# A change to a kernel

A Trainium2 kernel in raw Bass. Each change is traced through the code before it is run; then its result is given, and at the end why.

## The inputs

From the reference program:

~~~python
D_MODEL = 1024
BATCH = 1
SEQ = 256
DEPTH = 2
HEAD_DIM = 64
N_HEADS = D_MODEL // HEAD_DIM
D_MIX = N_HEADS * HEAD_DIM
H_A = N_HEADS // 2
H_B = N_HEADS - H_A
H_C = N_HEADS // 2
H_D = N_HEADS - H_C
D_FF = 256 * ((8 * D_MODEL + 3 * 256 - 1) // (3 * 256))
FFN_RES_WEIGHT = 0.5
Q_BLOCK = 128
MOBA_BLOCK = 256
MOBA_TOPK = 3
MOBA_Q_BLOCK = 64
DILATED_BRANCHES = ((128, 1), (512, 4), (2048, 16))
ROPE_THETA = 10000.0
RMS_EPS = 1e-6
N_EVEN = (DEPTH + 1) // 2
N_ODD = DEPTH // 2
DEPTH_2 = 1
NORM_EPS = 1e-6
PLE_DIM = 256
RW_HEADS = 8
RW_HEAD_DIM = 64
RW_WIDTH = RW_HEADS * RW_HEAD_DIM
RW_DECAY_LORA = 64
RW_ICLR_LORA = 64
RW_GATE_LORA = 128
RW_GN_EPS = 64e-5
RW_COLS = 3 * RW_WIDTH + 2 * RW_DECAY_LORA + 2 * RW_ICLR_LORA + RW_GATE_LORA
MLA_HEADS = 8
MLA_NOPE_DIM = 64
MLA_ROPE_DIM = 32
MLA_V_DIM = 64
MLA_QK_DIM = MLA_NOPE_DIM + MLA_ROPE_DIM
MLA_Q_RANK = 256
MLA_KV_RANK = 128
MLA_COLS = MLA_Q_RANK + MLA_KV_RANK + MLA_ROPE_DIM
N_BRANCHES = 2
def setup_inputs(seed=0):
    out = dict(first_inputs(seed))
    for name, value in second_inputs(seed + 1).items():
        if name != "x":
            out[name + "_2"] = value
    return out
def setup_inputs(seed=0):
    import zlib
    import numpy as np
    out = dict(_drawn_inputs(seed))
    spreads = {}
    factors = {'norm_ffn1': 2.891,
     'g_q_b': 7.936,
     'g_k_b': 8.0,
     'b_f': 3.716,
     'g_q_c': 6.557,
     'g_k_c': 6.888,
     'g_q_d': 8.0,
     'g_k_d': 8.0,
     'norm_ffn2': 3.442,
     'rw_w2_2': 64.0,
     'rw_a0_2': 3.967,
     'rw_k_k_2': 28.072,
     'rw_k_a_2': 8.646,
     'rw_gn_w_2': 26.584,
     'rw_gn_b_2': 64.0,
     'mla_g_qa_2': 8.0,
     'mla_g_kva_2': 5.497,
     'g_ple_2': 63.96,
     'rw_r_k_2': 5.367,
     'g_ffn_2': 8.0,
     'peer_u_2': 2.873}
    for name, (base, spread) in spreads.items():
        noise = np.random.default_rng([zlib.crc32(name.encode()), seed]).standard_normal(out[name].shape)
        drawn = base * np.exp(spread * noise) if base else spread * noise
        out[name] = __import__('jax').numpy.asarray(drawn.astype(out[name].dtype))
    for name, factor in factors.items():
        out[name] = (out[name] * factor).astype(out[name].dtype)
    return out
~~~

## The kernel

This version passes the check below. Parts that the changes do not touch are left out, as marked.

~~~python
from contextlib import ExitStack
import concourse.bass as bass
import numpy as np
from concourse import mybir
F32 = mybir.dt.float32
U32 = mybir.dt.uint32
F32R = mybir.dt.float32r
I32 = mybir.dt.int32
ACT = mybir.ActivationFunctionType
ALU = mybir.AluOpType
AX = mybir.AxisListType
P = 128
T = 256
D = 1024
KC = D // P
HD = 64
DFF = 2816
GROUPS = DFF // 256
CHUNKS = DFF // P
# ... lines 20 to 36 left out
CON = {}
# ... lines 38 to 47 left out
def constants():
# ... lines 49 to 67 left out
    put("cos", np.tile(np.cos(ang).T, (4, 1)))
    put("sin", np.tile(np.sin(ang).T, (4, 1)))
    turn = np.zeros((P, P))
# ... lines 71 to 75 left out
    turn = np.zeros((P, 32))
# ... lines 77 to 98 left out
    for name, at in VEC.items():
# ... lines 100 to 107 left out
def build(nc, A, out, stop=99):
    ctx = ExitStack()
    with ctx:
        sb = lambda name, shape, dt=F32: ctx.enter_context(nc.sbuf_tensor(name + "_sb", shape, dt))
        sem = lambda name: ctx.enter_context(nc.semaphore(name))
        xT = sb("xT", [P, KC, T])
        xn_at = nc.sbuf_base
        xn = sb("xn", [P, KC, T])
        sq_at = nc.sbuf_base
        sq = sb("sq", [P, KC, T])
        RING = 6
        ring = sb("ring", [P, RING, 2048])
# ... lines 120 to 125 left out
        small = sb("small", [P, 256])
        ARENA = 28416
        arena_at = nc.sbuf_base
        arena = sb("arena", [P, ARENA])
        bank = [ctx.enter_context(nc.psum_tensor(f"bank{b}", [P, 512], F32)) for b in range(8)]
        def view(at, *shape, dt=None):
            n = int(np.prod(shape))
            assert at + n <= ARENA
            v = arena[:, at : at + n]
            if dt is not None:
                v = v.bitcast(dt)
            names = "abcde"[: len(shape)]
            if len(shape) == 1:
                return v
            return v.rearrange(f"p ({' '.join(names)}) -> p {' '.join(names)}", **{n_: s for n_, s in zip(names[1:], shape[1:])})
        C = lambda name, w, off=0: con[:, CON[name] + off : CON[name] + off + w]
# ... lines 142 to 145 left out
        slot_loaded = [sem(f"slot{i}_loaded") for i in range(RING)]
        slot_free = sem("slot_free")
        sq_ready, ssq_ready, std_ready, xn_ready = sem("sq_ready"), sem("ssq_ready"), sem("std_ready"), sem("xn_ready")
# ... lines 149 to 154 left out
        def S(name):
            if name not in named:
                named[name] = sem(name)
            return named[name]
        SCALE = {0: 0.125, 1: 0.125, 2: 96.0 ** -0.5}
        fast = lambda name, shape, at_: nc.alloc_sbuf_tensor_at(name + "_sb", shape, F32R, offset=at_)
        hi_ready, split_ready, pair_used = sem("hi_ready"), sem("split_ready"), sem("pair_used")
        xh_ready, hraw_ready, hh_ready = sem("xh_ready"), sem("hraw_ready"), sem("hh_ready")
# ... lines 163 to 174 stand in the diff
        def place(kind, g):
            if kind == "down":
                return 3 * g + 4 if g < GROUPS - 1 else FFN_SLOTS - 1
            return (max(3 * g - 1, 0)) + (kind == "up")
        fill_of, fills = {}, [0] * 8
        def plan(label, b):
            fills[b] += 1
            assert label not in fill_of, label
            fill_of[label] = (b, fills[b])
        def fill_begin(pe, label):
            b, n = fill_of[label]
            if n > 1:
                pe.wait_ge(free[b], n - 1)
            return bank[b]
        def fill_end(ins, label):
            ins.then_inc(full[fill_of[label][0]], 1)
        def take(eng, label):
            b, n = fill_of[label]
            eng.wait_ge(full[b], n)
            return bank[b]
        def give(ins, label):
            ins.then_inc(free[fill_of[label][0]], 1)
        def emptied(eng, label):
            b, n = fill_of[label]
            eng.wait_ge(free[b], n)
# ... lines 200 to 202 left out
            def link(self, eng, ins):
                ins.then_inc(self.s, 1)
                self.n += 1
                eng.wait_ge(self.s, self.n)
        at = {}
# ... lines 208 to 216 left out
        at["br"] = k; k += 4
        at["wo", 2] = k; k += 4
# ... lines 219 to 228 stand in the diff
        ffn_w = [
            (A["ffn1_w_gate"][0], A["ffn1_w_up"][0], A["ffn1_w_down"][0]),
# ... lines 231 to 236 left out
        rows = lambda w: w.rearrange("(k p) n -> p k n", p=P)
        QK = view(0, 16, T)
# ... lines 239 to 280 stand in the diff
                        plan(("z", l, t), 4 + t % 2)
                    if t >= 2 and t % 2 == 0:
                        plan(("o", l, (t - 2) // 2), (t - 2) // 2 % 4)
                plan_soft(l, 8, 4)
            else:
                plan_soft(l, 16, 0)
# ... lines 287 to 299 stand in the diff
        YR = view(8960, 4, T)
        U0 = view(9984, 15, T + 2)
        CQ = view(13856, 2, T)
        CKV = view(14368, T)
        KR = view(14624, T)
        CQN = view(14880, 2, T)
        CKVN = view(15392, T)
        QM = view(15648, 8, T)
        KM = view(17696, 8, T)
# ... lines 309 to 316 stand in the diff
        ANG2 = view(26656, T)
        POS = view(26912, T, dt=I32)
# ... lines 319 to 335 left out
        TNTT = [view(UNIT + 2048 * u + 1536, 2, 2, P) for u in range(4)]
# ... lines 337 to 472 left out
        def _(sp):
            def fetch(k, dst, src, i=0, wait=True):
                if wait and k >= RING:
                    who, n = freed(k - RING)
                    sp.wait_ge(who, n + RING * i)
                sp.dma_start(dst, src).then_inc(slot_loaded[k % RING], 16)
            def ffn(f):
                gate, up, down = ffn_w[f]
                def part(kind, g, i=0):
                    k = at["ffn", f] + place(kind, g)
                    n0 = i * 512 + g * 256
# ... lines 484 to 500 left out
            def square(k0, w, n):
                for s in range(n):
                    fetch(k0 + s, slot(k0 + s, KC, 256), rows(w)[:, :, s * 256 : (s + 1) * 256])
            sp.wait_ge(loaded_x, 16)
# ... lines 505 to 511 stand in the diff
                if stop <= 3 * l + 2: return
            w2 = A["w_in_2"][0]
            cols = [(256 * s, 256 * s + 256) for s in range(9)] + [(2304, 2336)]
# ... lines 515 to 533 left out
        def _(pe):
            owed = [0]
            owed_pairs = [0]
            def mm(dst, lhsT, rhs, start, stop_, loose=False):
                return pe.matmul(dst, lhsT, rhs, start=start, stop=stop_, skip_group_check=loose)
            def mm3(dst, w_hi, w_lo, x_hi, x_lo, start, stop_, loose=False):
                first = mm(dst, w_hi, x_hi, start, False, loose)
                mm(dst, w_lo, x_hi, False, False, loose)
                return first, mm(dst, w_hi, x_lo, False, stop_, loose)
            def release(ins):
                assert not (owed[0] and owed_pairs[0])
                for n, who in ((owed, slot_free), (owed_pairs, pair_used)):
                    if n[0]:
                        ins.then_inc(who, n[0])
                        n[0] = 0
            def have(k, i=0):
                pe.wait_ge(slot_loaded[k % RING], 16 * (k // RING + 1) + 16 * i)
            def norm(n):
                dst = fill_begin(pe, ("ssq", n))
                for k in range(KC):
                    if k % 2 == 0:
                        pe.wait_ge(sq_ready, 4 * n + k // 2 + 1)
                    ins = mm(dst[:, 0:T], C("ones", P), sq[:, k, :], k == 0, k == KC - 1)
                    if k == 0:
# ... lines 558 to 564 stand in the diff
                        pe.wait_ge(hraw_ready, base + c - 1 + 4 * i)
                    for j, kind in enumerate(("gate", "up")):
                        if s == 0:
                            pe.wait_ge(split_ready, base_s + place(kind, g) + 1 + 6 * i)
                        hi = whi(kind, g).rearrange("p (k n) -> p k n", k=KC)
                        lo = wlo(kind, g).rearrange("p (k n) -> p k n", k=KC)
                        cols = slice(s * P, (s + 1) * P)
                        for kk in range(KC):
                            if c == 0 and j == 0:
                                pe.wait_ge(xn_ready, KC * n + kk + 1)
                            _, ins = mm3(b[:, j * T : (j + 1) * T], hi[:, kk, cols], lo[:, kk, cols],
                                         xh[:, kk, :], xl[:, kk, :], kk == 0, kk == KC - 1)
                        if s == 1 and j == 0:
                            ins.then_inc(pair_used, 1)
# ... lines 579 to 581 left out
                def down(c, i):
                    g = c // 2
                    if c % 2 == 0:
                        pe.wait_ge(split_ready, base_s + place("down", g) + 1 + 6 * i)
                    pe.wait_ge(h_ready, base + c + 1 + 4 * i)
                    hi = whi("down", g).rearrange("p (k n) -> p k n", k=2)[:, c % 2, :]
                    lo = wlo("down", g).rearrange("p (k n) -> p k n", k=2)[:, c % 2, :]
                    for m in range(KC):
                        cols = slice(m * P, (m + 1) * P)
                        first, ins = mm3(bank[m // 2][:, (m % 2) * T : (m % 2 + 1) * T], hi[:, cols], lo[:, cols],
# ... lines 592 to 613 left out
            def out_product(l, n_wait, src):
                for m in range(KC):
# ... lines 616 to 619 left out
                    for kk in range(KC):
# ... lines 621 to 624 left out
                        if kk == 0:
                            release(ins)
                    if m % 2:
                        fill_end(ins, ("y", l, m // 2))
# ... lines 629 to 635 stand in the diff
                            for qb in range(2):
                                ins = mm(b[:, qb * T : (qb + 1) * T], q_of(t)[:, qb * P : (qb + 1) * P], k_of(t), True, True)
                        else:
                            for a, w, qb in ((0, P, 0), (P, T, 1)):
                                ext = extra is not None and extra(t)
                                ins = mm(b[:, a : a + w], q_of(t)[:, qb * P : (qb + 1) * P], k_of(t)[:, 0:w], True, not ext)
# ... lines 642 to 658 stand in the diff
                        ptb = (PT2 if both else PT)[u % 2]
                        o = b[(u % 2) * HD : (u % 2 + 1) * HD, 0:T]
                        mm(o, v_of(u, 0), ptb[:, 0:T], True, False)
# ... lines 662 to 668 left out
            def stick():
                for t in range(8 + 2):
# ... lines 671 to 683 left out
                    if t >= 2:
# ... lines 685 to 690 left out
                        ins = mm(o[:, P:T], VT[:, 1, u * HD : (u + 1) * HD], PT[u % 2][:, T : T + P], False, True)
                        if u % 2:
                            fill_end(ins, pair)
# ... lines 694 to 737 stand in the diff
                if l == 0:
                    stick()
                else:
                    pe.wait_ge(S("hn_ready"), 12)
                    pe.wait_ge(S("forget_ready"), 32)
                pe.wait_ge(S("rope_ready"), 4 * (l + 1))
# ... lines 744 to 749 left out
            def second_in():
                for s in range(10):
# ... lines 752 to 755 left out
                    for half in range(1 if s == 9 else 2):
                        m = 2 * s + half
                        b = fill_begin(pe, ("u", m))
                        for kk in range(KC):
                            if m == 0:
                                pe.wait_ge(xn_ready, KC * 6 + kk + 1)
# ... lines 762 to 781 left out
            def latent():
# ... lines 783 to 808 left out
                for j in range(5):
                    b = fill_begin(pe, ("mrot", j))
                    if j < 4:
                        emptied(pe, ("mq", 2 * j))
                        emptied(pe, ("mq", 2 * j + 1))
                        src = QM[64:96, 2 * j : 2 * j + 2, :].rearrange("p a b -> p (a b)")
                    else:
                        emptied(pe, ("u", 18))
                        src = KR[64:96, :]
# ... lines 818 to 827 left out
            def recurrence():
# ... lines 829 to 847 left out
                for j in range(4):
                    c, half = j // 2, j % 2
# ... lines 850 to 870 left out
                for w, (d, c) in enumerate(WAVES):
# ... lines 872 to 929 left out
                    if w < 2:
                        for u in range(4):
                            b = fill_begin(pe, ("ST", w, u))
                            for e in range(2):
                                ps = slice(64 * e, 64 * e + 64)
                                cols = slice(u * P + e * HD, u * P + (e + 1) * HD)
# ... lines 936 to 938 left out
                for name in ("gmean", "gvar"):
                    for j in range(2):
# ... lines 941 to 946 left out
                        src = YR if name == "gmean" else sq
# ... lines 948 to 1055 left out
        def _(act):
            chain = Chain(act_done)
            act.dma_start(xT[:, :, :], rows(A["xT"])).then_inc(loaded_x, 16)
# ... lines 1059 to 1062 left out
            act.wait_ge(loaded_v, 16)
            def high(f, kind, g, i=0):
# ... lines 1065 to 1075 stand in the diff
                    high(f, "gate", 0)
                    high(f, "up", 0)
                act.preload_act_table(ACT.Sqrt)
                for m in range(4):
                    residual_done(act, n, [m])
# ... lines 1081 to 1089 stand in the diff
                if f == 0:
                    high(f, "gate", 0)
# ... lines 1092 to 1094 left out
                if f == 0:
                    act.dma_start(con[:, NFIRST:NCON], A["con"][:, NFIRST:NCON]).then_inc(S("masks_loaded"), 16)
                    act.dma_start(WF, rows(A["w_in_cd"][0])[:, :, 3 * D : 3 * D + 8]).then_inc(S("wf_loaded"), 16)
                    act.dma_start(small[0:8, 40:41], A["b_f"].rearrange("a n -> n a")).then_inc(S("bf_loaded"), 16)
                act.preload_act_table(ACT.Silu)
                def chunk(c, i=0):
                    act.wait_ge(gu_ready, base + c + 1 + 4 * i)
                    act.activation(sgate[:, c % 2, :], bank[4 + c % 2][:, 0:T], ACT.Silu).then_inc(silu_ready, 1)
                    act.wait_ge(hraw_ready, base + c + 1 + 4 * i)
                    act.activation(HH[:, c % 2, :], hT[:, c % 2, :], ACT.Copy).then_inc(hh_ready, 1)
# ... lines 1105 to 1110 left out
                        chunk(c, i)
                for c in range(CHUNKS - 3, CHUNKS):
# ... lines 1113 to 1152 stand in the diff
                    act.wait_ge(S("bf_loaded"), 16)
                    chain.link(act, act.activation(FG[0:8, 0, :], b[0:8, 0:T], ACT.Abs, bias=small[0:8, 40:41]))
                    chain.link(act, act.activation(FG[0:8, 0, :], FG[0:8, 0, :], ACT.Exp, scale=-1.0))
                    act.activation(FG[0:8, 0, :], FG[0:8, 0, :], ACT.Ln, bias=C("one", 1)[0:8, :]).then_inc(S("fln_ready"), 1)
                else:
                    for t in range(8 + 1):
                        if t < 8:
# ... lines 1160 to 1164 left out
                            act.activation(zl, zl, ACT.Ln, bias=C("one", 1)).then_inc(S("ln_ready"), 1)
# ... lines 1166 to 1170 left out
            def second_in():
# ... lines 1172 to 1176 left out
                for m in range(19):
                    b = take(act, ("u", m))[:, 0:T]
                    if m < 15:
                        dst = U0[:, m, 1 : T + 1]
                    elif m < 17:
                        dst = CQ[:, m - 15, :]
                    elif m == 17:
                        dst = CKV
                    else:
                        dst, b = KR[64:96, :], b[64:96, :]
# ... lines 1187 to 1309 left out
            act.dma_start(PIN, rows(A["pT"])).then_inc(S("p_loaded"), 16)
# ... lines 1311 to 1313 left out
        def _(dve):
            chain = Chain(dve_done)
            link = lambda ins: chain.link(dve, ins)
            dve.wait_ge(loaded_x, 16)
            dve.wait_ge(loaded_c, 16)
# ... lines 1319 to 1340 stand in the diff
            def ffn(f):
                base = CHUNKS * f
# ... lines 1343 to 1347 left out
                def chunk(c, i=0):
                    dve.wait_ge(silu_ready, base + c + 1 + 4 * i)
                    if base + c >= 2:
                        dve.wait_ge(h_ready, base + c - 1 + 4 * i)
                    dve.tensor_tensor(hT[:, c % 2, :], sgate[:, c % 2, :], bank[4 + c % 2][:, T : 2 * T],
                                      ALU.mult).then_inc(hraw_ready, 1)
                    dve.wait_ge(hh_ready, base + c + 1 + 4 * i)
                    dve.tensor_tensor(HL[:, c % 2, :], hT[:, c % 2, :], HH[:, c % 2, :], ALU.subtract).then_inc(h_ready, 1)
# ... lines 1356 to 1364 left out
                for m in range(4):
                    dve.wait_ge(y_ready, 4 * f + m + 1)
                    xs = xT[:, 2 * m : 2 * m + 2, :].rearrange("p a b -> p (a b)")
                    dve.scalar_tensor_tensor(out=xs, in0=bank[m][:, :], scalar=0.5, in1=xs, op0=ALU.mult,
                                             op1=ALU.add).then_inc(x_ready, 1)
            def residual(label, done=True):
                for m in range(4):
                    b = take(dve, (*label, m))
                    xs = xT[:, 2 * m : 2 * m + 2, :].rearrange("p a b -> p (a b)")
                    give(dve.tensor_tensor(xs, xs, b[:, :], ALU.add), (*label, m))
            def mix_out(l, pair, dst):
                b = take(dve, ("o", l, pair))
# ... lines 1377 to 1387 stand in the diff
                            mask = mask_of(t)
                            dve.tensor_tensor_reduce(sm[t % 2][:, 0:P], b[:, 0:P], mask[:, 0:P], 1.0, -3.0e38,
                                                     ALU.add, ALU.max, mx[:, 0:1])
# ... lines 1391 to 1397 stand in the diff
                        if both:
# ... lines 1399 to 1424 stand in the diff
                    dve.wait_ge(S("fln_ready"), 1)
                    give(dve.tensor_scalar(FG[0:8, 1, :], b[0:8, 0:T], small[0:8, 40:41], 0.0, ALU.add, ALU.min), ("forget", 1))
                    emptied(dve, ("forget", 1))
                    link(dve.tensor_tensor(FG[0:8, 2, :], FG[0:8, 1, :], FG[0:8, 0, :], ALU.subtract))
                    link(dve.memset(FG[0:8, 1, :], 1.0))
# ... lines 1430 to 1450 stand in the diff
                            dve.wait_ge(S("abs_ready"), t + 1)
                            z, r, zl = bank[4 + t % 2][:, 0:384], ZR[t % 2][:, 0:384], ZL[t % 2][:, 0:384]
                            link(dve.tensor_scalar(r, z, 0.0, 0.125, ALU.max, ALU.mult))
                            dve.wait_ge(S("ln_ready"), t + 1)
                            dve.tensor_tensor(zl, zl, r, ALU.add).then_inc(S("softplus_ready"), 1)
# ... lines 1456 to 1461 left out
            def second_in():
# ... lines 1463 to 1465 left out
                for g in range(3):
# ... lines 1467 to 1472 left out
                    for m in range(5 * g, 5 * g + 5):
                        dve.scalar_tensor_tensor(out=US[:, m, :], in0=US[:, m, :], scalar=V("rw_mu_2", m),
                                                 in1=U0[:, m, 1 : T + 1], op0=ALU.mult, op1=ALU.add).then_inc(S("shifted"), 1)
# ... lines 1476 to 1865 left out
    take = lambda name: np.ascontiguousarray(np.asarray(inputs[name]))
# ... lines 1867 to 1887 left out
~~~

## The check

Each version is built for the chip and then run in the instruction-level simulator with its race detector on. The run must end, and the outputs must be finite and agree with the reference within bounds. A version can fail by a data race, a semaphore race, a deadlock, NaN or inf, wrong values, a read of memory that it has not written, or a refusal by the build. The simulator fills memory that was never written with NaN and refuses most reads of bytes that still belong to an earlier tile.

## Change 1, to the kernel above

~~~diff
--- before.py
+++ after.py
@@ -163,12 +163,20 @@
         xh = fast("xh", [P, KC, T], xn_at)
         xl = fast("xl", [P, KC, T], sq_at)
         PAIR = {("gate", 0): 8192, ("up", 0): 12288, ("gate", 1): 0, ("up", 1): 4096, ("down", 0): 16384, ("down", 1): 16384}
-        parts = fast("parts", [P, 5 * 4096], arena_at)
+        parts = fast("parts", [P, 26112], arena_at)
         whi = lambda kind, g: parts[:, PAIR[kind, g % 2] : PAIR[kind, g % 2] + 2048]
         wlo = lambda kind, g: parts[:, PAIR[kind, g % 2] + 2048 : PAIR[kind, g % 2] + 4096]
         HH = fast("h_high", [P, 2, T], arena_at + 4 * 20480)
         HL = fast("h_low", [P, 2, T], arena_at + 4 * 20992)
         FFN_SLOTS = 3 * GROUPS
+        QKV_SLOTS = 12
+        SPLIT0, _split = {}, 0
+        for _phase, _count in ((("ffn", 0), FFN_SLOTS), (("qkv", 0), QKV_SLOTS), (("ffn", 1), FFN_SLOTS),
+                               (("ffn", 2), FFN_SLOTS), (("qkv", 1), QKV_SLOTS), (("ffn", 3), FFN_SLOTS)):
+            SPLIT0[_phase] = _split
+            _split += _count
+        qhi = lambda s: parts[:, (22016, 8192, 12288)[s % 3] :][:, 0:2048]
+        qlo = lambda s: parts[:, (24064, 10240, 14336)[s % 3] :][:, 0:2048]
         def splits_after(c):
             g = c // 2
             return [("down", g)] if c % 2 == 0 else [("gate", g + 2), ("up", g + 2)] if g + 2 < GROUPS else []
@@ -219,10 +227,10 @@
         at["wq"] = k; k += 8
         at["pg"] = k; k += 4
         at["pp"] = k; k += 1
-        ffn_at = [at["ffn", f] for f in range(4)]
+        split_at = [(at[phase], FFN_SLOTS if phase[0] == "ffn" else QKV_SLOTS) for phase in SPLIT0]
         def freed(k):
-            before = sum(min(max(k - a, 0), FFN_SLOTS) for a in ffn_at)
-            if any(a <= k < a + FFN_SLOTS for a in ffn_at):
+            before = sum(min(max(k - a, 0), n) for a, n in split_at)
+            if any(a <= k < a + n for a, n in split_at):
                 return split_ready, before + 1
             return slot_free, k - before + 1
         slot = lambda k, *shape: ring[:, k % RING, 0 : int(np.prod(shape))].rearrange("p (k n) -> p k n", k=shape[0])
@@ -239,42 +247,47 @@
         VT = view(4096, 2, D)
         MIX = view(6144, KC, T)
         SM = [view(8192 + 512 * j, 512) for j in range(2)]
-        PR = [view(9216 + 512 * j, 512) for j in range(2)]
+        PR = [view(a, 512) for a in (9216, 9728, 15872)]
         PT = [view(10240 + 512 * j, 512) for j in range(2)]
         ZR = [view(11264 + 512 * j, 512) for j in range(2)]
         ZL = [view(12288 + 512 * j, 512) for j in range(2)]
-        HSQ = [view(13312 + 512 * j, 512) for j in range(2)]
-        HSTD = [view(14336 + 512 * j, 512) for j in range(2)]
-        ROT = view(15360, 512)
+        HSQ = [view(26112 + 512 * j, 512) for j in range(2)]
+        HSTD = [view(27136 + 512 * j, 512) for j in range(2)]
+        ROT = view(6144, 512)
         WF = view(ARENA - KC * 8, KC, 8)
         FG = view(16448, 4, T)
         FL = view(17472, 8, T)
         FR = view(19520, 8, T)
-        MX = small[:, 0:4]
-        NM = small[:, 4:8]
-        RS = small[:, 8:12]
-        RI = small[:, 12:16]
+        MX, NM, RS, RI = (small[:, 128 + 6 * j : 134 + 6 * j] for j in range(4))
         unit_base = {0: 0, 1: 8, 2: 24}
         N_SOFT = {0: 8, 1: 16, 2: 8}
         qk_pairs = {
             0: [(4, "g_q_b", 1), (6, "g_q_b", 1), (12, "g_k_b", 1), (14, "g_k_b", 1)],
-            1: [(0, "g_q_c", 0), (2, "g_q_c", 0), (8, "g_k_c", 0), (10, "g_k_c", 0),
-                (4, "g_q_d", 1), (6, "g_q_d", 1), (12, "g_k_d", 1), (14, "g_k_d", 1)],
+            1: [(4, "g_q_d", 1), (6, "g_q_d", 1), (12, "g_k_d", 1), (14, "g_k_d", 1),
+                (0, "g_q_c", 0), (2, "g_q_c", 0), (8, "g_k_c", 0), (10, "g_k_c", 0)],
         }
+        QK_STEPS = (4, 6, 12, 14, 0, 2, 8, 10)
+        def chunks_of(l, s):
+            if s < 4:
+                return [("v", l, 2 * s), ("v", l, 2 * s + 1)]
+            return [("qk", l, QK_STEPS[s - 4]), ("qk", l, QK_STEPS[s - 4] + 1)]
+        def norms_at(l, s):
+            n = len(qk_pairs[l])
+            return [i for i in ([s - 5] if s < 11 else [6, 7]) if 0 <= i < n]
+        def turns_at(s):
+            return [s - 7] if 0 <= s - 7 < 4 else []
         def plan_norm(n):
             plan(("ssq", n), 7)
         def plan_layer(l):
-            for m in range(16):
-                plan(("qk", l, m), 4 + m % 3)
-            for j in range(8):
-                plan(("v", l, j), 4 + (16 + j) % 3)
+            for s in range(QKV_SLOTS):
+                for j, label in enumerate(chunks_of(l, s)):
+                    plan(label, 4 + (2 * s + j) % 3)
+                for i in norms_at(l, s):
+                    plan(("hssq", l, i), i % 2)
+                for i in turns_at(s):
+                    plan(("rot", l, i), 2 + i % 2)
             if l == 1:
                 plan(("forget", l), 7)
-            for i, (m, g, rope) in enumerate(qk_pairs[l]):
-                plan(("hssq", l, i), 4 + i % 2)
-            for i, (m, g, rope) in enumerate(qk_pairs[l]):
-                if rope:
-                    plan(("rot", l, i), 6 + i % 2)
             if l == 0:
                 for t in range(8 + 2):
                     if t < 8:
@@ -287,13 +300,13 @@
             for m in range(4):
                 plan(("y", l, m), m)
         def plan_soft(l, n, pair0):
-            for t in range(n + 2):
+            for t in range(n + 3):
                 if t < n:
                     plan(("s", l, t), 4 + t % 2)
-                if 1 <= t <= n:
-                    plan(("pt", l, t - 1), 6 + (t - 1) % 2)
-                if t >= 2 and t % 2 == 0:
-                    plan(("o", l, pair0 + (t - 2) // 2), (pair0 + (t - 2) // 2) % 4)
+                if 2 <= t < n + 2:
+                    plan(("pt", l, t - 2), 6 + t % 2)
+                if t >= 3 and t % 2:
+                    plan(("o", l, pair0 + (t - 3) // 2), (pair0 + (t - 3) // 2) % 4)
         US = view(0, 15, T)
         GATES = view(3840, 16, T)
         YM = view(7936, 4, T)
@@ -309,8 +322,7 @@
         VM = view(19744, 2, 512)
         COSM = view(20768, T)
         SINM = view(21024, T)
-        SM2 = [view(21280 + 512 * j, 512) for j in range(2)]
-        PR2 = [view(22304 + 512 * j, 512) for j in range(2)]
+        PR2 = [view(21280 + 512 * j, 512) for j in range(3)]
         PT2 = [view(23328 + 512 * j, 512) for j in range(2)]
         TMPM = view(24352, 8, T)
         ANG = view(26400, T)
@@ -505,7 +517,9 @@
             for l, w_in in ((0, A["w_in_ab"][0]), (1, A["w_in_cd"][0])):
                 ffn(2 * l)
                 if stop <= 3 * l: return
-                square(at["qkv", l], w_in, 12)
+                for s in range(QKV_SLOTS):
+                    n0 = 2 * D + 256 * s if s < 4 else QK_STEPS[s - 4] * P
+                    fetch(at["qkv", l] + s, slot(at["qkv", l] + s, KC, 256), rows(w_in)[:, :, n0 : n0 + 256])
                 square(at["wo", l], A["w_out"][l], 4)
                 if stop <= 3 * l + 1: return
                 ffn(2 * l + 1)
@@ -558,7 +572,7 @@
                         release(ins)
                 fill_end(ins, ("ssq", n))
             def ffn(f, n):
-                base, base_s = CHUNKS * f, FFN_SLOTS * f
+                base, base_s = CHUNKS * f, SPLIT0["ffn", f]
                 def gate_up(c, i):
                     b, s, g = bank[4 + c % 2], c % 2, c // 2
                     if c >= 2:
@@ -629,7 +643,7 @@
                         owed[0] += 1
             def soft(l, n, pair0, q_of, k_of, v_of, both, extra=None):
                 base = unit_base[l]
-                for t in range(n + 2):
+                for t in range(n + 3):
                     if t < n:
                         b = fill_begin(pe, ("s", l, t))
                         if both:
@@ -642,17 +656,17 @@
                                 if ext:
                                     ins = mm(b[:, a : a + w], FL[0:2, t, qb * P : (qb + 1) * P], FR[0:2, t, 0:w], False, True)
                         fill_end(ins, ("s", l, t))
-                    if 1 <= t <= n:
-                        u = t - 1
+                    if 2 <= t < n + 2:
+                        u = t - 2
                         b = fill_begin(pe, ("pt", l, u))
                         pe.wait_ge(S("weights_ready"), base + u + 1)
-                        pr = (PR2 if both else PR)[u % 2]
+                        pr = (PR2 if both else PR)[u % 3]
                         moves = ((0, 0), (P, 2 * P), (2 * P, P), (3 * P, 3 * P)) if both else ((0, 0), (P, P), (2 * P, 2 * P))
                         for src, dst in moves:
                             ins = pe.transpose(b[:, dst : dst + P], pr[:, src : src + P], ident)
                         fill_end(ins, ("pt", l, u))
-                    if t >= 2:
-                        u = t - 2
+                    if t >= 3:
+                        u = t - 3
                         pair = ("o", l, pair0 + u // 2)
                         b = fill_begin(pe, pair) if u % 2 == 0 else bank[fill_of[pair][0]]
                         emptied(pe, ("pt", l, u))
@@ -694,44 +708,48 @@
             def layer(l):
                 if l == 0:
                     pe.wait_ge(S("masks_loaded"), 16)
-                for s in range(12):
-                    k = at["qkv", l] + s
-                    have(k)
-                    w = slot(k, KC, 256)
-                    for half in range(2):
-                        label = ("qk", l, 2 * s + half) if s < 8 else ("v", l, 2 * (s - 8) + half)
+                first = 4 * l
+                for s in range(QKV_SLOTS):
+                    pe.wait_ge(split_ready, SPLIT0["qkv", l] + s + 1)
+                    w_hi = qhi(s).rearrange("p (k n) -> p k n", k=KC)
+                    w_lo = qlo(s).rearrange("p (k n) -> p k n", k=KC)
+                    for half, label in enumerate(chunks_of(l, s)):
                         b = fill_begin(pe, label)
+                        cols = slice(half * P, (half + 1) * P)
                         for kk in range(KC):
                             if s == 0 and half == 0:
                                 pe.wait_ge(xn_ready, KC * (1 + 3 * l) + kk + 1)
-                            if s < 8:
-                                ins = mm(b[:, 0:T], w[:, kk, half * P : (half + 1) * P], xn[:, kk, :], kk == 0, kk == KC - 1)
+                            if s < 4:
+                                head_, ins = mm3(b[:, 0:T], xh[:, kk, cols], xl[:, kk, cols], w_hi[:, kk, :], w_lo[:, kk, :],
+                                                 kk == 0, kk == KC - 1)
                             else:
-                                ins = mm(b[:, 0:T], xn[:, kk, half * P : (half + 1) * P], w[:, kk, :], kk == 0, kk == KC - 1)
+                                head_, ins = mm3(b[:, 0:T], w_hi[:, kk, cols], w_lo[:, kk, cols], xh[:, kk, :], xl[:, kk, :],
+                                                 kk == 0, kk == KC - 1)
                             if kk == 0:
-                                release(ins)
+                                release(head_)
                         fill_end(ins, label)
-                    owed[0] += 1
+                    owed_pairs[0] += 1
+                    for i in norms_at(l, s):
+                        b = fill_begin(pe, ("hssq", l, i))
+                        pe.wait_ge(S("hsq_ready"), first + i + 1)
+                        ins = mm(b[:, 0:512], C("heads", P), HSQ[i % 2], True, True)
+                        fill_end(ins, ("hssq", l, i))
+                    for i in turns_at(s):
+                        m = qk_pairs[l][i][0]
+                        b = fill_begin(pe, ("rot", l, i))
+                        pe.wait_ge(S("hn_ready"), first + i + 1)
+                        fill_end(mm(b[:, 0:512], C("turn", P), QK[:, m : m + 2, :].rearrange("p a b -> p (a b)"), True, True),
+                                 ("rot", l, i))
                 if l == 1:
                     b = fill_begin(pe, ("forget", 1))
                     pe.wait_ge(S("wf_loaded"), 16)
                     for kk in range(KC):
-                        ins = mm(b[0:8, 0:T], WF[:, kk, :], xn[:, kk, :], kk == 0, kk == KC - 1)
+                        ins = mm(b[0:8, 0:T], WF[:, kk, :], xn[:, kk, :], kk == 0, False)
                         if kk == 0:
                             release(ins)
+                        ins = mm(b[0:8, 0:T], WF[:, kk, :], sq[:, kk, :], False, kk == KC - 1)
                     fill_end(ins, ("forget", 1))
-                first = 4 * l
-                for i, (m, g, rope) in enumerate(qk_pairs[l]):
-                    b = fill_begin(pe, ("hssq", l, i))
-                    pe.wait_ge(S("hsq_ready"), first + i + 1)
-                    fill_end(mm(b[:, 0:512], C("heads", P), HSQ[i % 2], True, True), ("hssq", l, i))
-                for i, (m, g, rope) in enumerate(qk_pairs[l]):
-                    if rope:
-                        b = fill_begin(pe, ("rot", l, i))
-                        pe.wait_ge(S("hn_ready"), first + i + 1)
-                        fill_end(mm(b[:, 0:512], C("turn", P), QK[:, m : m + 2, :].rearrange("p a b -> p (a b)"), True, True),
-                                 ("rot", l, i))
-                for m in (13, 14, 15):
+                for m in (9, 10, 11):
                     emptied(pe, ("qk", l, m))
                 for j in (5, 6, 7):
                     emptied(pe, ("v", l, j))
@@ -1065,11 +1083,19 @@
                 k = at["ffn", f] + place(kind, g)
                 act.wait_ge(slot_loaded[k % RING], 16 * (k // RING + 1) + 16 * i)
                 order = 3 * (g - (1 if kind == "down" else 2)) + {"gate": 1, "up": 2, "down": 3}[kind]
-                if FFN_SLOTS * f + order > 0:
-                    act.wait_ge(pair_used, FFN_SLOTS * f + order + 6 * i)
+                if order > 0 or f == 2:
+                    act.wait_ge(pair_used, SPLIT0["ffn", f] + order + 6 * i)
                 act.activation(whi(kind, g), ring[:, k % RING, :], ACT.Copy).then_inc(hi_ready, 1)
+            def high_qkv(l, s):
+                k, base = at["qkv", l] + s, SPLIT0["qkv", l]
+                act.wait_ge(slot_loaded[k % RING], 16 * (k // RING + 1))
+                if s:
+                    act.wait_ge(pair_used, base + s - (2 if s > 2 else 3))
+                act.activation(qhi(s), ring[:, k % RING, :], ACT.Copy).then_inc(hi_ready, 1)
             def norm(n):
                 f = {0: 0, 2: 1, 3: 2, 5: 3}.get(n)
+                if n in (1, 4):
+                    high_qkv(n // 3, 0)
                 if f is not None and f > 0:
                     if n in (2, 5):
                         take(act, ("y", n // 3, 0))
@@ -1081,9 +1107,9 @@
                     act.activation(sq[:, 2 * m : 2 * m + 2, :], xT[:, 2 * m : 2 * m + 2, :], ACT.Square).then_inc(sq_ready, 1)
                 src = take(act, ("ssq", n))
                 give(act.activation(std[:, :], src[:, 0:T], ACT.Sqrt, bias=eps(0), scale=1.0 / D), ("ssq", n))
-                if f is not None:
+                if n <= 5:
                     for k in range(KC):
-                        act.wait_ge(S("xraw_ready"), KC * f + k + 1)
+                        act.wait_ge(S("xraw_ready"), KC * n + k + 1)
                         act.activation(xh[:, k, :], sq[:, k, :], ACT.Copy).then_inc(xh_ready, 1)
             def ffn(f):
                 base = CHUNKS * f
@@ -1113,40 +1139,54 @@
                     chunk(c)
             def soft(l, n, both):
                 base = unit_base[l]
-                sm, pr, ptb = (SM2, PR2, PT2) if both else (SM, PR, PT)
-                for t in range(n + 1):
+                sm, pr, ptb = (None, PR2, PT2) if both else (SM, PR, PT)
+                for t in range(n + 2):
                     if t < n:
                         act.wait_ge(S("max_ready"), base + t + 1)
                         src = take(act, ("s", l, t)) if both else sm[t % 2]
                         for qb, (a, w) in enumerate(((0, T), (T, T)) if both else ((0, P), (P, T))):
-                            c = 2 * (t % 2) + qb
-                            ins = act.activation(pr[t % 2][:, a : a + w], src[:, a : a + w], ACT.Exp,
+                            c = 2 * (t % 3) + qb
+                            ins = act.activation(pr[t % 3][:, a : a + w], src[:, a : a + w], ACT.Exp,
                                                  bias=NM[:, c : c + 1], scale=SCALE[l], accum_out=RS[:, c : c + 1])
                             if not both:
                                 ins.then_inc(S("exp_ready"), 1)
                         if both:
                             give(ins, ("s", l, t))
-                    if t >= 1:
-                        u = t - 1
+                    if t >= 2:
+                        u = t - 2
                         b = take(act, ("pt", l, u))
                         w = 512 if both else 384
                         give(act.activation(ptb[u % 2][:, 0:w], b[:, 0:w], ACT.Copy), ("pt", l, u))
             def layer(l):
                 if l == 0:
                     act.wait_ge(S("masks_loaded"), 16)
-                for m in range(16):
-                    b = take(act, ("qk", l, m))
-                    give(act.activation(QK[:, m, :], b[:, 0:T], ACT.Copy), ("qk", l, m))
-                for m in (13, 14, 15):
-                    emptied(act, ("qk", l, m))
-                first = 4 * l
-                for i, (m, g, rope) in enumerate(qk_pairs[l]):
-                    act.activation(HSQ[i % 2], QK[:, m : m + 2, :].rearrange("p a b -> p (a b)"),
-                                   ACT.Square).then_inc(S("hsq_ready"), 1)
+                act.preload_act_table(ACT.Sqrt)
+                high_qkv(l, 1)
+                high_qkv(l, 2)
+                first, n = 4 * l, len(qk_pairs[l])
+                def roots(i):
                     b = take(act, ("hssq", l, i))
                     if i >= 2:
                         act.wait_ge(S("hn_ready"), first + i - 1)
                     give(act.activation(HSTD[i % 2], b[:, 0:512], ACT.Sqrt, bias=eps(0), scale=1.0 / HD), ("hssq", l, i))
+                for s in range(QKV_SLOTS):
+                    if s >= 4:
+                        for _, _, m in chunks_of(l, s):
+                            b = take(act, ("qk", l, m))
+                            give(act.activation(QK[:, m, :], b[:, 0:T], ACT.Copy), ("qk", l, m))
+                    if s + 3 < QKV_SLOTS:
+                        high_qkv(l, s + 3)
+                    if 0 <= s - 4 < n:
+                        for label in chunks_of(l, s):
+                            emptied(act, label)
+                        i = s - 4
+                        m = qk_pairs[l][i][0]
+                        act.activation(HSQ[i % 2], QK[:, m : m + 2, :].rearrange("p a b -> p (a b)"),
+                                       ACT.Square).then_inc(S("hsq_ready"), 1)
+                    if 0 <= s - 5 < n:
+                        roots(s - 5)
+                if n == 8:
+                    roots(7)
                 act.preload_act_table_set("natural_log_exp_and_others")
                 if l == 1:
                     b = take(act, ("forget", 1))
@@ -1319,22 +1359,29 @@
             dve.wait_ge(loaded_v, 16)
             def low(f, kind, g, i=0):
                 k = at["ffn", f] + place(kind, g)
-                dve.wait_ge(hi_ready, FFN_SLOTS * f + place(kind, g) + 1 + 6 * i)
+                dve.wait_ge(hi_ready, SPLIT0["ffn", f] + place(kind, g) + 1 + 6 * i)
                 dve.tensor_tensor(wlo(kind, g), ring[:, k % RING, :], whi(kind, g), ALU.subtract).then_inc(split_ready, 1)
+            def low_qkv(l, s):
+                k = at["qkv", l] + s
+                dve.wait_ge(hi_ready, SPLIT0["qkv", l] + s + 1)
+                dve.tensor_tensor(qlo(s), ring[:, k % RING, :], qhi(s), ALU.subtract).then_inc(split_ready, 1)
             def norm(n):
                 name, c0 = norm_g[n]
                 f = {0: 0, 2: 1, 3: 2, 5: 3}.get(n)
+                if n in (1, 4):
+                    low_qkv(n // 3, 0)
                 if f is not None and f > 0:
                     low(f, "gate", 0)
                 emptied(dve, ("ssq", n))
                 link(dve.reciprocal(rstd[:, :], std[:, :]))
-                raw = xn if f is None else sq
-                for k in range(KC + (0 if f is None else 2)):
+                split = n <= 5
+                raw = sq if split else xn
+                for k in range(KC + (2 if split else 0)):
                     if k < KC:
                         dve.scalar_tensor_tensor(out=raw[:, k, :], in0=xT[:, k, :], scalar=V(name, c0 + k), in1=rstd[:, :],
-                                                 op0=ALU.mult, op1=ALU.mult).then_inc(xn_ready if f is None else S("xraw_ready"), 1)
-                    if f is not None and k >= 2:
-                        dve.wait_ge(xh_ready, KC * f + k - 1)
+                                                 op0=ALU.mult, op1=ALU.mult).then_inc(S("xraw_ready") if split else xn_ready, 1)
+                    if split and k >= 2:
+                        dve.wait_ge(xh_ready, KC * n + k - 1)
                         dve.tensor_tensor(xl[:, k - 2, :], sq[:, k - 2, :], xh[:, k - 2, :], ALU.subtract).then_inc(xn_ready, 1)
                 if f is not None and f > 0:
                     low(f, "up", 0)
@@ -1377,11 +1424,11 @@
                 give(dve.tensor_copy(dst[:, pair, :], b[:, 0:T]), ("o", l, pair))
             def soft(l, n, pair0, both, mask_of, dst):
                 base = unit_base[l]
-                sm, pr = (SM2, PR2) if both else (SM, PR)
-                for t in range(n + 4):
+                sm, pr = (None, PR2) if both else (SM, PR)
+                for t in range(n + 5):
                     if t < n:
                         b = take(dve, ("s", l, t))
-                        mx = MX[:, 2 * (t % 2) : 2 * (t % 2) + 2]
+                        mx = MX[:, 2 * (t % 3) : 2 * (t % 3) + 2]
                         if both:
                             link(dve.tensor_reduce(mx, b[:, 0:512].rearrange("p (a b) -> p a b", a=2), AX.X, ALU.max))
                         else:
@@ -1391,7 +1438,7 @@
                             give(dve.tensor_tensor_reduce(sm[t % 2][:, P : 3 * P], b[:, P : 3 * P], mask[:, P : 3 * P], 1.0,
                                                           -3.0e38, ALU.add, ALU.max, mx[:, 1:2]), ("s", l, t))
                             emptied(dve, ("s", l, t))
-                        dve.tensor_scalar(NM[:, 2 * (t % 2) : 2 * (t % 2) + 2], mx, -SCALE[l], None, ALU.mult)\
+                        dve.tensor_scalar(NM[:, 2 * (t % 3) : 2 * (t % 3) + 2], mx, -SCALE[l], None, ALU.mult)\
                            .then_inc(S("max_ready"), 1)
                     if 1 <= t <= n:
                         u = t - 1
@@ -1399,26 +1446,50 @@
                             emptied(dve, ("s", l, u))
                         else:
                             dve.wait_ge(S("exp_ready"), 2 * (base + u + 1))
-                        c = 2 * (u % 2)
+                        c = 2 * (u % 3)
                         link(dve.reciprocal(RI[:, c : c + 2], RS[:, c : c + 2]))
                         for qb, (a, w) in enumerate(((0, T), (T, T)) if both else ((0, P), (P, T))):
-                            v = pr[u % 2][:, a : a + w]
+                            v = pr[u % 3][:, a : a + w]
                             ins = dve.tensor_scalar(v, v, RI[:, c + qb : c + qb + 1], None, ALU.mult)
                         ins.then_inc(S("weights_ready"), 1)
-                    if t >= 3 and (t - 3) % 2:
-                        mix_out(l, pair0 + (t - 3) // 2, dst)
+                    if t >= 4 and t % 2:
+                        mix_out(l, pair0 + (t - 4) // 2, dst)
             def layer(l):
                 if l == 0:
                     dve.wait_ge(S("masks_loaded"), 16)
-                for j in range(8):
-                    b = take(dve, ("v", l, j))
-                    give(dve.tensor_copy(VT[:, j % 2, (j // 2) * 256 : (j // 2 + 1) * 256], b[:, 0:T]), ("v", l, j))
-                for i, (m, g, rope) in enumerate(qk_pairs[l]):
+                low_qkv(l, 1)
+                low_qkv(l, 2)
+                def normalise(i):
+                    m, g, rope = qk_pairs[l][i]
                     emptied(dve, ("hssq", l, i))
                     link(dve.reciprocal(HSTD[i % 2], HSTD[i % 2]))
                     qk = QK[:, m : m + 2, :].rearrange("p a b -> p (a b)")
                     dve.scalar_tensor_tensor(out=qk, in0=qk, scalar=V(g), in1=HSTD[i % 2], op0=ALU.mult,
                                              op1=ALU.mult).then_inc(S("hn_ready"), 1)
+                def turn(i):
+                    m = qk_pairs[l][i][0]
+                    b = take(dve, ("rot", l, i))
+                    qk = QK[:, m : m + 2, :]
+                    table = lambda name: C(name, T).unsqueeze(1).broadcast_to([P, 2, T])
+                    rot = ROT.rearrange("p (a b) -> p a b", a=2)
+                    if 4 * l + i:
+                        dve.wait_ge(S("rope_ready"), 4 * l + i)
+                    give(dve.tensor_tensor(rot, b[:, 0:512].rearrange("p (a b) -> p a b", a=2), table("sin"), ALU.mult),
+                         ("rot", l, i))
+                    link(dve.tensor_tensor(qk, qk, table("cos"), ALU.mult))
+                    emptied(dve, ("rot", l, i))
+                    dve.tensor_tensor(qk, qk, rot, ALU.add).then_inc(S("rope_ready"), 1)
+                for s in range(QKV_SLOTS):
+                    if s < 4:
+                        for _, _, j in chunks_of(l, s):
+                            b = take(dve, ("v", l, j))
+                            give(dve.tensor_copy(VT[:, j % 2, (j // 2) * 256 : (j // 2 + 1) * 256], b[:, 0:T]), ("v", l, j))
+                    if s + 3 < QKV_SLOTS:
+                        low_qkv(l, s + 3)
+                    for i in norms_at(l, s):
+                        normalise(i)
+                    for i in turns_at(s):
+                        turn(i)
                 if l == 1:
                     b = take(dve, ("forget", 1))
                     dve.wait_ge(S("bf_loaded"), 16)
@@ -1430,21 +1501,6 @@
                     link(dve.tensor_tensor_scan(FG[0:8, 3, :], FG[0:8, 1, :], FG[0:8, 2, :], 0.0, ALU.mult, ALU.add))
                     dve.tensor_scalar(FG[0:8, 0, :], FG[0:8, 3, :], 8.0, None, ALU.mult).then_inc(S("sums_ready"), 1)
                     dve.tensor_scalar(FG[0:8, 1, :], FG[0:8, 3, :], -8.0, None, ALU.mult).then_inc(S("sums_ready"), 1)
-                roped = 4 * l
-                for i, (m, g, rope) in enumerate(qk_pairs[l]):
-                    if rope:
-                        b = take(dve, ("rot", l, i))
-                        qk = QK[:, m : m + 2, :]
-                        table = lambda name: C(name, T).unsqueeze(1).broadcast_to([P, 2, T])
-                        rot = ROT.rearrange("p (a b) -> p a b", a=2)
-                        if roped:
-                            dve.wait_ge(S("rope_ready"), roped)
-                        roped += 1
-                        give(dve.tensor_tensor(rot, b[:, 0:512].rearrange("p (a b) -> p a b", a=2), table("sin"), ALU.mult),
-                             ("rot", l, i))
-                        link(dve.tensor_tensor(qk, qk, table("cos"), ALU.mult))
-                        emptied(dve, ("rot", l, i))
-                        dve.tensor_tensor(qk, qk, rot, ALU.add).then_inc(S("rope_ready"), 1)
                 if l == 0:
                     for t in range(8 + 4):
                         if t < 8:
~~~

### Trace

1. Hunks in order.
- `parts` grows to 26112 words. New `SPLIT0`, `qhi` and `qlo` use arena words 22016, 8192 and 12288.
- `freed`: the qkv ring slots move from `slot_free` to `split_ready`.
- Views: `PR` has three buffers, the third at 15872. `HSQ`, `HSTD` and `ROT` move. `MX`/`NM`/`RS`/`RI` go to `small` 128..152.
- Plan: v chunks come first, `hssq` uses banks 0/1 and `rot` banks 2/3, interleaved. The soft pipeline gains one stage. `SM2` goes and `PR2` has three buffers.
- SP: the fetch order follows `QK_STEPS`.
- PE: `base_s`, the soft lag, `mm3` in `layer`, and the forget product over `xn` plus `sq`.
- ACT: `high_qkv`, the `pair_used` waits, `xraw_ready` by n, the soft lag, the layer loop.
- DVE: `low_qkv`, the split norm, the soft lag, the layer loop.

2. Space. The last split half is 24064..26112, the end of `parts`. `HSQ` is 26112..27136, `HSTD` 27136..28160, `WF` 28352..28416. `HH`/`HL` end at 21504 and `FR` at 21568, below 22016. These regions are disjoint and the arena does not grow.

3. Does `qhi(0)` land on live FFN data? `high_qkv(l, 0)` runs in norms 1 and 4 with no `pair_used` wait. FFN pairs end at 20480 and `HL` at 21504, so 22016 is idle. For l=1 its last reader was s=9 of layer 0, before out_product and FFN 1. Closed.

4. Reuse of the other pairs. `SPLIT0` gives ffn0 0, qkv0 33, ffn1 45, ffn2 78, qkv1 111, ffn3 123. For l=0, s=1 waits 33+1-3 = 31, gate 10 used (3*10+1), which held 8192. s=2 waits 32, up 10, which held 12288. s=3 waits 34, meaning s=0 used. s=11 waits 42, meaning s=8 used. The release of s rides on the first matmul of s+1. The Trainium skill's TensorE page says matmuls start and complete in program order, so that increment covers the earlier reads.

5. `if order > 0 or f == 2`: do f=1 and f=3 lose a needed wait? Their first gate and up pairs replace attention data, not FFN pairs. In norms 2 and 5 `take(act, ("y", n // 3, 0))` precedes gate 0 and up 0, so PE has finished all transposes and SM, PR and PT are dead. up 1 at 4096..8192 covers `MIX`, read by all four y banks; it is split after the `residual_done` loop over m in 0..3. For f=2, gate 0 waits 78-5 = 73, only gate 9 of ffn1, while 8192 last held gate 10. ACT's own `gu_ready` wait for chunk 21 comes before norm 3, and covers gate 10 and up 10. Closed.

6. Ring accounting. `freed(33)` gives split_ready 34; `freed(45)` gives slot_free 1. DVE increments `split_ready` in slot order, after hi has read the slot. PE no longer adds to `owed` for qkv. Does the assert in `release` fire? After s=11 `owed_pairs` is 1 and `owed` 0. For l=0 the first `release` in `stick` clears it, before out_product's own `owed[0] += 1`; for l=1 the forget product does. It does not fire.

7. Norm. With n<=5 split, ACT waits `xraw_ready` KC*n+k+1 and DVE `xh_ready` KC*n+k-1; each norm adds 8, so n=1 starts at 9. `xn_ready` still gets 8 per norm, and norm 6 uses `raw = xn`. `xh` and `xl` alias `xn` and `sq` exactly. The forget product therefore reads hi and lo as F32 from written bytes, and hi plus lo restores the value.

8. Chunk indices. s=0..3 fetch columns 2048+256s and fill v 2s, 2s+1 (token halves), stationary `xh` 128 columns, moving `w_hi` 256. s=4 fetches column 512 for m=4,5; s=11 column 1280 for m=10,11. `qk_pairs[1]` is reordered to match s=4+i. Bank numbers follow 2s+j: the last fills are m=9 on bank 4, m=10 on 5, m=11 on 6, as in `for m in (9, 10, 11)`.

9. Does the interleave lock up? PE s=5: split 5 comes from DVE s=2. hssq 0 needs ACT s=4, whose `high_qkv(7)` waits base+5, released by the first matmul of s=5. That precedes hssq 0. PE s=6: `high_qkv(6)` waits base+4, met at s=4. At ACT s=5, `high_qkv(8)` waits base+6, met by PE s=6's first matmul, whose bank 4 was emptied at ACT s=4. Then HSQ 1 precedes `roots(0)`, so PE s=6's hssq 1 is fed. PE s=7: rot 0 needs hn 1 from DVE s=5, which needs `low_qkv(8)` and roots 0, both available. s=11 with n=8: hssq 6 and 7 need hsq 7 (ACT s=10) and 8 (ACT s=11, before `roots(6)`). `roots(7)` needs hn first+6, from DVE s=10. No cycle.

10. Buffers there. HSQ[0] for i=2 is written at ACT s=6, after `roots(0)` took the product that read it. HSTD[0] for i=2 waits hn first+1. DVE rewrites QK only after roots, hence after the square; the cosine product follows `take` of rot, after PE read QK. Banks 0..3 last held FFN sums; `residual` reads them before `xn_ready`, which PE waits on at s=0.

11. `ROT` now sits on MIX 0 and 1. It is written at s=7 or later, when wlo of up 1 is dead. Can stick's `mix_out` overwrite it during the last add, since stick precedes PE's rope wait in layer 0? DVE runs `link(dve.tensor_scalar(r, z, ...))` in stick first and waits for a later DVE instruction; the Trainium skill gives VectorE a strict FIFO queue. PE's o result lies later still. Closed.

12. Soft. PE at t does s(t), pt(t-2), o(t-3); weights(t-2) come from DVE t-1. ACT exp(t) writes pr[t%3] after taking pt(t-3) at t-1, so PE has read it, and RS was read by DVE before that transpose. SM[t%2] is rewritten after exp_ready for t-2. PT[u%2] is rewritten only after pt(u+2) is taken, issued after o(u). `mix_out` runs at t=5,7,..., pairs 0,1,...; n=16 ends at t=19, pair 7, inside n+5. PE's o(15) is at t=18, inside n+3. For n=8 the last is t=11, pair 3.

13. `PR2` is 21280..22816, below `PT2` at 23328. PR[2] ends at 16384, below FG at 16448, and shares bytes with qlo(11), read by PE before any score. Whether left-out lines use `small` 128..152 or `SM2` cannot be seen; the printed users do not.

14. Legality. The split halves come from ACT copies and DVE subtracts into F32R, as the FFN does with the same shapes. GpSimd gains no PSUM operand. Each new matmul stays within one bank.

15. Weighing: no printed line leads to a fault. The riskiest access is the qkv split reusing FFN pairs 8192 and 12288, closed by the `pair_used` values 31 and 32 of step 4; next is ROT on MIX, closed by step 11. The residual risk is in left-out users of `small`. The forecast is a pass.

Verdict before the run: it passes the check (chance of passing: 82 in 100).

### Result

The version read memory that it had not written, or went out of bounds.

~~~text
RuntimeError: Attempt to read data for sbuf tensor xn_sb (id: 7) accessed memory that's potentially conflicting with
  - xh_sb_49 (line 160, 
~~~

## Trying a fix

The message refuses a read of `xn_sb`, because its bytes potentially conflict with `xh_sb_49`, created through `fast` at line 160; the text is cut after that. `xh` lies at `xn_at` and `xl` at `sq_at`. Norm 4 now splits, so ACT last writes those bytes as `xh` and DVE as `xl`. The layer 1 forget product still reads `xn[:, kk, :]`, and the change's new matmul reads `sq[:, kk, :]`. Step 7 took right addresses and written bytes as enough, but the bytes belong to the aliasing tensors. The condition `split = n <= 5` set this off; it serves the split and must stay. The repair must name the owning tensors while keeping F32 operands beside `WF`. Both matmuls need it, since `sq` would meet `xl` next. The other printed layer matmuls already use `xh` and `xl`.

~~~diff
--- before.py
+++ after.py
@@ -745,8 +745,8 @@
                     pe.wait_ge(S("wf_loaded"), 16)
                     for kk in range(KC):
-                        ins = mm(b[0:8, 0:T], WF[:, kk, :], xn[:, kk, :], kk == 0, False)
+                        ins = mm(b[0:8, 0:T], WF[:, kk, :], xh[:, kk, :].bitcast(F32), kk == 0, False)
                         if kk == 0:
                             release(ins)
-                        ins = mm(b[0:8, 0:T], WF[:, kk, :], sq[:, kk, :], False, kk == KC - 1)
+                        ins = mm(b[0:8, 0:T], WF[:, kk, :], xl[:, kk, :].bitcast(F32), False, kk == KC - 1)
                     fill_end(ins, ("forget", 1))
                 for m in (9, 10, 11):
~~~

Both reads now go through the tensors that wrote the bytes, and the F32 bitcast keeps the operand type of `WF`, so high plus low still restores the normalised value. Addresses, waits and increments are unchanged. The new risk is a refusal of the bitcast from F32R; `view` shows the same call for an integer type. A later fault in layer 1 or in left-out users of `small` may have been hidden. A pass is more likely. Chance of passing: 84 in 100.

The patched version passed the check.

The run confirms that reading through `xh` and `xl` clears the refusal; no run tested the `sq` line alone, and the patched version was not run on a chip. The patch only quiets the check: addresses, order and results stay the same, and nothing is given up. The F32 views could also be made beside `xl`. "The other printed layer matmuls already use `xh` and `xl`" holds for the `mm3` calls; of the other two, the `hssq` product reads `HSQ[i % 2]` and the `rot` product reads `QK`.

## Why change 1 failed

The deciding rule comes from the check's wording and the message: bytes belong to the tensor that last wrote them, and most reads under another name are refused. Before the change, norm 4 had `f` None, so DVE wrote `raw = xn` and the forget product read it under that name. By the code a chip would see identical bytes, already ordered by `xn_ready` at `s == 0`. Only the checker objects.

The trace in hindsight. Step 7 went wrong. It visited the right lines, noted that "`xh` and `xl` alias `xn` and `sq` exactly", and closed with "reads hi and lo as F32 from written bytes". The name of the reader was never tested against the name of the last writer. The printed code showed the mismatch: `xh` and `xl` come from separate `nc.alloc_sbuf_tensor_at` calls. Step 7's arithmetic, that hi plus lo restores the value, was sound.

Step 2's "These regions are disjoint" is false of `FR` (19520 to 21568), which shares words with `HH` and `HL` (20480 to 21504). The new split region at 22016 is clear of all three. Step 10 names `residual` as the reader of the FFN sums in banks 0..3; in the printed code that reader is the last loop of DVE's `ffn`, which waits on `y_ready`, and the step's conclusion stands. The counts rechecked in steps 4, 5 and 8 hold. Step 15's "no printed line leads to a fault" is false, since the forget product's lines are printed, and it ranked the wrong access as riskiest.

To carry over. When a change makes a producer write through a second tensor whose bytes overlap the first, list every reader of the old name up to the next write under that name and check that it reads those bytes through the last writer's tensor (bitcast for dtype), since this simulator tracks ownership and not only written bytes.
